# Order of weight-chunk loads on the sync queue around the feed-forward phase and the hand-over to the next attention phase

A Trainium2 kernel in raw Bass, reviewed for correctness before it was run.

## The reference

~~~python
import math
import jax, jax.numpy as jnp
from jax import lax
import numpy as np
D_MODEL = 1024
BATCH = 1
SEQ = 2048
DEPTH = 1
D_S5 = 256
S5_GROUP = 16
S5_GROUPS = D_S5 // S5_GROUP
S5_STATE = 64
D_RG = 256
RG_BLOCKS = 8
RG_BLOCK = D_RG // RG_BLOCKS
RG_CONV = 4
RG_C = 8.0
N_HEADS = 8
N_KV_HEADS = 2
HEAD_DIM = 64
D_ATTN = N_HEADS * HEAD_DIM
KV_DIM = N_KV_HEADS * HEAD_DIM
Q_PER_KV = N_HEADS // N_KV_HEADS
IDX_HEADS = 8
IDX_DIM = 64
TOPK_MAX = 256
Q_BLOCK = 128
D_MIX = D_S5 + D_RG + D_ATTN
ROPE_THETA = 10000.0
D_FF = -(-8 * D_MODEL // (3 * 256)) * 256
D_PLE = 256
ALPHA = (2.0 * DEPTH) ** 0.25
BETA = (8.0 * DEPTH) ** -0.25
LN_EPS = 1e-5
IN_SIZES = (D_S5, D_RG, D_RG, D_ATTN, KV_DIM, KV_DIM, IDX_HEADS * IDX_DIM, IDX_DIM, IDX_HEADS)
N_IN = sum(IN_SIZES)
kernel_name = "hybrid_s5_rglru_dsa_deepnorm"
def _split_points():
    pts, acc = [], 0
    for s in IN_SIZES[:-1]:
        acc += s
        pts.append(acc)
    return pts
def layer_norm(x, g, b):
    xf = x.astype(jnp.float32)
    mu = jnp.mean(xf, axis=-1, keepdims=True)
    var = jnp.mean(jnp.square(xf - mu), axis=-1, keepdims=True)
    return ((xf - mu) * lax.rsqrt(var + LN_EPS) * g + b).astype(x.dtype)
def rope_tables(positions, dim):
    inv = ROPE_THETA ** (-jnp.arange(0, dim, 2, dtype=jnp.float32) / dim)
    ang = positions.astype(jnp.float32)[..., None] * inv
    return jnp.cos(ang)[:, :, None, :], jnp.sin(ang)[:, :, None, :]
def rope(x, cos, sin):
    cos = cos.astype(x.dtype)
    sin = sin.astype(x.dtype)
    x1, x2 = jnp.split(x, 2, axis=-1)
    return jnp.concatenate([x1 * cos - x2 * sin, x2 * cos + x1 * sin], axis=-1)
def _complex_linear_combine(e1, e2):
    a1r, a1i, b1r, b1i = e1
    a2r, a2i, b2r, b2i = e2
    ar = a2r * a1r - a2i * a1i
    ai = a2r * a1i + a2i * a1r
    br = a2r * b1r - a2i * b1i + b2r
    bi = a2r * b1i + a2i * b1r + b2i
    return ar, ai, br, bi
def _real_linear_combine(e1, e2):
    a1, b1 = e1
    a2, b2 = e2
    return a2 * a1, a2 * b1 + b2
def s5_mixer(u, lam_re, lam_im, log_step, b_re, b_im, c_re, c_im, d_skip, w_glu, b_glu):
    bsz, L, _ = u.shape
    uf = u.astype(jnp.float32)
    ug = uf.reshape(bsz, L, S5_GROUPS, S5_GROUP)
    lr = lam_re.astype(jnp.float32)
    li = lam_im.astype(jnp.float32)
    step = jnp.exp(log_step.astype(jnp.float32))[:, None]
    mag = jnp.exp(lr * step)
    ar = mag * jnp.cos(li * step)
    ai = mag * jnp.sin(li * step)
    den = lr * lr + li * li
    nr, ni = ar - 1.0, ai
    cr = (nr * lr + ni * li) / den
    ci = (ni * lr - nr * li) / den
    br = b_re.astype(jnp.float32)
    bi = b_im.astype(jnp.float32)
    bbr = cr[..., None] * br - ci[..., None] * bi
    bbi = cr[..., None] * bi + ci[..., None] * br
    bu_r = jnp.einsum('blgc,gpc->blgp', ug, bbr)
    bu_i = jnp.einsum('blgc,gpc->blgp', ug, bbi)
    a_r = jnp.broadcast_to(ar, bu_r.shape)
    a_i = jnp.broadcast_to(ai, bu_r.shape)
    _, _, xr, xi = lax.associative_scan(_complex_linear_combine, (a_r, a_i, bu_r, bu_i), axis=1)
    y = (jnp.einsum('blgp,gcp->blgc', xr, c_re.astype(jnp.float32))
         - jnp.einsum('blgp,gcp->blgc', xi, c_im.astype(jnp.float32)))
    y = y.reshape(bsz, L, D_S5) + d_skip.astype(jnp.float32) * uf
    y = jax.nn.gelu(y)
    y = y * jax.nn.sigmoid(y @ w_glu.astype(jnp.float32) + b_glu.astype(jnp.float32))
    return y.astype(u.dtype)
def rglru_mixer(xr, gate, conv_w, conv_b, wa, ba, wx, bx, lam):
    bsz, L, _ = xr.shape
    xpad = jnp.pad(xr, ((0, 0), (RG_CONV - 1, 0), (0, 0)))
    xc = conv_b
    for k in range(RG_CONV):
        xc = xc + conv_w[k] * xpad[:, k:k + L]
    xb = xc.reshape(bsz, L, RG_BLOCKS, RG_BLOCK)
    r = jax.nn.sigmoid(jnp.einsum('blhi,hij->blhj', xb, wa).reshape(bsz, L, D_RG) + ba)
    ig = jax.nn.sigmoid(jnp.einsum('blhi,hij->blhj', xb, wx).reshape(bsz, L, D_RG) + bx)
    log_a = -RG_C * r.astype(jnp.float32) * jax.nn.softplus(-lam.astype(jnp.float32))
    a = jnp.exp(log_a)
    mult = jnp.sqrt(-jnp.expm1(2.0 * log_a))
    bvals = mult * (ig * xc).astype(jnp.float32)
    _, h = lax.associative_scan(_real_linear_combine, (a, bvals), axis=1)
    return h.astype(xr.dtype) * jax.nn.gelu(gate)
def dsa_mixer(q, k, v, qi, ki, wi, positions):
    bsz, L, _ = q.shape
    q = q.reshape(bsz, L, N_HEADS, HEAD_DIM)
    k = k.reshape(bsz, L, N_KV_HEADS, HEAD_DIM)
    v = v.reshape(bsz, L, N_KV_HEADS, HEAD_DIM)
    qi = qi.reshape(bsz, L, IDX_HEADS, IDX_DIM)
    cos, sin = rope_tables(positions, HEAD_DIM)
    q = rope(q, cos, sin)
    k = rope(k, cos, sin)
    qi = rope(qi, cos, sin)
    ki = rope(ki[:, :, None, :], cos, sin)[:, :, 0]
    top = min(TOPK_MAX, L // 4)
    nblk = L // Q_BLOCK
    q_b = q.reshape(bsz, nblk, Q_BLOCK, N_KV_HEADS, Q_PER_KV, HEAD_DIM).transpose(1, 0, 2, 3, 4, 5)
    qi_b = qi.reshape(bsz, nblk, Q_BLOCK, IDX_HEADS, IDX_DIM).transpose(1, 0, 2, 3, 4)
    wi_b = wi.reshape(bsz, nblk, Q_BLOCK, IDX_HEADS).transpose(1, 0, 2, 3)
    key_pos = jnp.arange(L)
    idx_scale = (IDX_HEADS * IDX_DIM) ** -0.5
    att_scale = HEAD_DIM ** -0.5
    def block(args):
        blk, qb, qib, wib = args
        t = blk * Q_BLOCK + jnp.arange(Q_BLOCK)
        causal = key_pos[None, :] <= t[:, None]
        rel = jax.nn.relu(jnp.einsum('bthd,bsd->bths', qib, ki).astype(jnp.float32))
        score = jnp.einsum('bths,bth->bts', rel, wib.astype(jnp.float32)) * idx_scale
        score = jnp.where(causal[None], score, -jnp.inf)
        _, idx = lax.top_k(score, top)
        valid = idx <= t[None, :, None]
        k_sel = jax.vmap(lambda kk, ii: kk[ii])(k, idx)
        v_sel = jax.vmap(lambda vv, ii: vv[ii])(v, idx)
        logits = jnp.einsum('btgrd,btkgd->btgrk', qb, k_sel).astype(jnp.float32) * att_scale
        logits = jnp.where(valid[:, :, None, None, :], logits, -jnp.inf)
        probs = jax.nn.softmax(logits, axis=-1).astype(v.dtype)
        o = jnp.einsum('btgrk,btkgd->btgrd', probs, v_sel)
        return o.reshape(bsz, Q_BLOCK, D_ATTN)
    out = lax.map(block, (jnp.arange(nblk), q_b, qi_b, wi_b))
    return out.transpose(1, 0, 2, 3).reshape(bsz, L, D_ATTN)
def setup_inputs(seed: int = 0) -> dict:
    key = jax.random.key(seed)
    ks = iter(jax.random.split(key, 48))
    f32 = jnp.float32
    def nrm(shape, scale):
        return scale * jax.random.normal(next(ks), shape, f32)
    x = nrm((BATCH, SEQ, D_MODEL), 1.0)
    p = nrm((DEPTH, BATCH, SEQ, D_PLE), 1.0)
    offs = jax.random.randint(next(ks), (BATCH, 1), 0, 4096, dtype=jnp.int32)
    positions = (offs + jnp.arange(SEQ, dtype=jnp.int32)[None, :]).astype(jnp.int32)
    ln_emb_g = 1.0 + nrm((D_MODEL,), 0.02)
    ln_emb_b = nrm((D_MODEL,), 0.02)
    w_in = nrm((DEPTH, D_MODEL, N_IN), D_MODEL ** -0.5)
    s5_lam_re = -0.5 + nrm((DEPTH, S5_GROUPS, S5_STATE), 0.01)
    s5_lam_im = math.pi * jnp.arange(S5_STATE, dtype=f32) + nrm((DEPTH, S5_GROUPS, S5_STATE), 0.01)
    s5_log_step = jax.random.uniform(next(ks), (DEPTH, S5_GROUPS), f32, math.log(1e-3), math.log(1e-1))
    s5_b_re = nrm((DEPTH, S5_GROUPS, S5_STATE, S5_GROUP), (2 * S5_GROUP) ** -0.5)
    s5_b_im = nrm((DEPTH, S5_GROUPS, S5_STATE, S5_GROUP), (2 * S5_GROUP) ** -0.5)
    s5_c_re = nrm((DEPTH, S5_GROUPS, S5_GROUP, S5_STATE), S5_STATE ** -0.5)
    s5_c_im = nrm((DEPTH, S5_GROUPS, S5_GROUP, S5_STATE), S5_STATE ** -0.5)
    s5_d = nrm((DEPTH, D_S5), 1.0)
    s5_w_glu = nrm((DEPTH, D_S5, D_S5), D_S5 ** -0.5)
    s5_b_glu = nrm((DEPTH, D_S5), 0.02)
    rg_conv_w = nrm((DEPTH, RG_CONV, D_RG), RG_CONV ** -0.5)
    rg_conv_b = nrm((DEPTH, D_RG), 0.02)
    rg_wa = nrm((DEPTH, RG_BLOCKS, RG_BLOCK, RG_BLOCK), RG_BLOCK ** -0.5)
    rg_ba = nrm((DEPTH, D_RG), 0.02)
    rg_wx = nrm((DEPTH, RG_BLOCKS, RG_BLOCK, RG_BLOCK), RG_BLOCK ** -0.5)
    rg_bx = nrm((DEPTH, D_RG), 0.02)
    a_c = jax.random.uniform(next(ks), (DEPTH, D_RG), f32, 0.9, 0.999)
    a0 = a_c ** (1.0 / RG_C)
    rg_lam = jnp.log(a0) - jnp.log1p(-a0)
    w_out = nrm((DEPTH, D_MIX, D_MODEL), BETA * D_MIX ** -0.5)
    ln1_g = 1.0 + nrm((DEPTH, D_MODEL), 0.02)
    ln1_b = nrm((DEPTH, D_MODEL), 0.02)
    ffn_w_up = nrm((DEPTH, D_MODEL, 2 * D_FF), D_MODEL ** -0.5)
    ffn_w_down = nrm((DEPTH, D_FF, D_MODEL), BETA * D_FF ** -0.5)
    ple_w_gate = nrm((DEPTH, D_MODEL, D_MODEL), D_MODEL ** -0.5)
    ple_w_proj = nrm((DEPTH, D_PLE, D_MODEL), BETA * D_PLE ** -0.5)
    ln2_g = 1.0 + nrm((DEPTH, D_MODEL), 0.02)
    ln2_b = nrm((DEPTH, D_MODEL), 0.02)
    return {
        "x": x, "p": p, "positions": positions,
        "ln_emb_g": ln_emb_g, "ln_emb_b": ln_emb_b, "w_in": w_in,
        "s5_lam_re": s5_lam_re, "s5_lam_im": s5_lam_im, "s5_log_step": s5_log_step,
        "s5_b_re": s5_b_re, "s5_b_im": s5_b_im, "s5_c_re": s5_c_re, "s5_c_im": s5_c_im,
        "s5_d": s5_d, "s5_w_glu": s5_w_glu, "s5_b_glu": s5_b_glu,
        "rg_conv_w": rg_conv_w, "rg_conv_b": rg_conv_b, "rg_wa": rg_wa, "rg_ba": rg_ba,
        "rg_wx": rg_wx, "rg_bx": rg_bx, "rg_lam": rg_lam,
        "w_out": w_out, "ln1_g": ln1_g, "ln1_b": ln1_b,
        "ffn_w_up": ffn_w_up, "ffn_w_down": ffn_w_down,
        "ple_w_gate": ple_w_gate, "ple_w_proj": ple_w_proj,
        "ln2_g": ln2_g, "ln2_b": ln2_b,
    }
def reference(x, p, positions, ln_emb_g, ln_emb_b, w_in,
              s5_lam_re, s5_lam_im, s5_log_step, s5_b_re, s5_b_im, s5_c_re, s5_c_im,
              s5_d, s5_w_glu, s5_b_glu,
              rg_conv_w, rg_conv_b, rg_wa, rg_ba, rg_wx, rg_bx, rg_lam,
              w_out, ln1_g, ln1_b, ffn_w_up, ffn_w_down, ple_w_gate, ple_w_proj,
              ln2_g, ln2_b):
    pts = _split_points()
    h = layer_norm(x, ln_emb_g, ln_emb_b)
    for i in range(DEPTH):
        proj = h @ w_in[i]
        u_s5, x_rg, g_rg, q, k, v, qi, ki, wi = jnp.split(proj, pts, axis=-1)
        y_s5 = s5_mixer(u_s5, s5_lam_re[i], s5_lam_im[i], s5_log_step[i], s5_b_re[i], s5_b_im[i],
                        s5_c_re[i], s5_c_im[i], s5_d[i], s5_w_glu[i], s5_b_glu[i])
        y_rg = rglru_mixer(x_rg, g_rg, rg_conv_w[i], rg_conv_b[i], rg_wa[i], rg_ba[i],
                           rg_wx[i], rg_bx[i], rg_lam[i])
        y_at = dsa_mixer(q, k, v, qi, ki, wi, positions)
        mix = jnp.concatenate([y_s5, y_rg, y_at], axis=-1) @ w_out[i]
        h = layer_norm(ALPHA * h + mix, ln1_g[i], ln1_b[i])
        gate_up = h @ ffn_w_up[i]
        g_ff, u_ff = jnp.split(gate_up, 2, axis=-1)
        ffn = (jax.nn.silu(g_ff) * u_ff) @ ffn_w_down[i]
        ple = jax.nn.sigmoid(h @ ple_w_gate[i]) * (p[i] @ ple_w_proj[i])
        h = layer_norm(ALPHA * h + ffn + ple, ln2_g[i], ln2_b[i])
    return h
_drawn_inputs = setup_inputs
def setup_inputs(seed=0):
    import zlib
    import numpy as np
    out = dict(_drawn_inputs(seed))
    spreads = {}
    factors = {'ln_emb_g': 2.824,
     's5_lam_re': 64.0,
     's5_lam_im': 64.0,
     's5_log_step': 64.0,
     's5_b_re': 64.0,
     's5_b_im': 64.0,
     's5_c_re': 64.0,
     's5_c_im': 64.0,
     's5_b_glu': 64.0,
     'rg_conv_b': 3.605,
     'rg_ba': 28.691,
     'rg_bx': 29.082,
     'ln1_g': 2.817,
     'ln1_b': 2.762,
     'ln2_g': 7.652,
     'ln2_b': 8.021}
    for name, (base, spread) in spreads.items():
        noise = np.random.default_rng([zlib.crc32(name.encode()), seed]).standard_normal(out[name].shape)
        drawn = base * np.exp(spread * noise) if base else spread * noise
        out[name] = __import__('jax').numpy.asarray(drawn.astype(out[name].dtype))
    for name, factor in factors.items():
        out[name] = (out[name] * factor).astype(out[name].dtype)
    return out
~~~

## The kernel before

This version deadlocked:

~~~text
DeadlockException: Deadlock detected!
simulate(): machine quiescent with 19 timeline(s) still parked — deadlock:
  core 0 I-11019: parked on SemWait { wait: SyncWait { sync_type: semaphore, id: 181, ant_name: Some("down_added"), wait_mode: sem_ge_imm, wait_value: Some(45), wait_reg: None }, receive_overhead_ns: 7 }
  core 0 I-11020: parked on DeviceAcquire { device: Engine { engine: DVE, component: WAIT_STAGE }, role: OTHER, parts: DeviceParts { mask: 65535, mode: 0 } }
  core 0 I-11022: parked on DeviceAcquire { device: Engine { engine: DVE, component: WAIT_STAGE }, role: OTHER, parts: DeviceParts { mask: 65535, mode: 0 } }
  core 0 I-11023: parked on DeviceAcquire { device: Engine { engine: DVE, component: WAIT_STAGE }, role: OTHER, parts: DeviceParts { mask: 65535, mode: 0 } }
  core 0 I-11025: parked on DeviceAcquire { device: Engine { engine: DVE, component: WAIT_STAGE }, role: OTHER, parts: DeviceParts { mask: 65535, mode: 0 } }
  core 0 I-11026: parked on DeviceAcquire { device: Engine { engine: DVE, component: WAIT_STAGE }, role: OTHER, parts: DeviceParts { mask: 65535, mode: 0 } }
  core 0 I-11028: parked on DeviceAcquire { device: Engine { engine: DVE, component: WAIT_STAGE }, role: OTHER, parts: DeviceParts { mask: 65535, mode: 0 } }
  core 0 I-11029: parked on DeviceAcquire { device: Engine { engine: DVE, component: WAIT_STAGE }, role: OTHER, parts: DeviceParts { mask: 65535, mode: 0 } }
[cut]
~~~

Parts that the change does not touch are left out, as marked.

~~~python
import math
from contextlib import ExitStack
import numpy as np
import concourse.bass as bass
from concourse import mybir
P = 128
D = 1024
SEQ = 2048
SB = 512
NSB = SEQ // SB
R = SB // P
KT = D // P
D_S5, S5_GROUP, S5_GROUPS, S5_STATE = 256, 16, 16, 64
NST = S5_GROUPS * S5_STATE // P
TW = 256
SUBS = SB // TW
STEPS = SUBS * NST
RG_CONV = 4
HEADS, HD, KVH = 8, 64, 2
TOPK = 256
N_IN = 2120
D_FF = 2816
NF = D_FF // P
PARTS = [(0, 2)] + [(f, 4) for f in range(2, NF, 4)]
ACTS = 5
D_PLE = 256
ALPHA = 2.0 ** 0.25
EPS = 1e-5
C_XRG, C_GRG, C_Q, C_K, C_QI, C_KI = 256, 512, 768, 1280, 1536, 2048
UNIT = 512
SLOTS = 3
CH = 1024
MARK = -3.4e38
NEG = -3.0e38
BIG = 1.0e30
TWO_PI = 2 * math.pi
MAGIC = 12582912.0
GELU_C, GELU_K = 0.044715, math.sqrt(2 / math.pi)
# ... lines 39 to 52 left out
SETUP_ANGLES = 22
SETUP_MATRICES = SETUP_ANGLES + 47
SETUP_PHASES = SETUP_MATRICES + 2 + 6 * 8
MIX_T = KT + 3 * R
def attend_t(s):
    return sum(HEADS * len(pieces(width(row_tile(s, r)))) + 1 for r in range(R)) + KT
def t_start():
    t, at = 2, {}
    at["mix", 0] = t
    t += MIX_T
    at["att", 0] = t
    t += attend_t(0)
    for s in range(NSB):
        if s + 1 < NSB:
            at["mix", s + 1] = t
            t += MIX_T
        at["ffn", s] = t
        t += D_PLE // P
        if s + 1 < NSB:
            at["att", s + 1] = t
            t += attend_t(s + 1)
    return at
T_AT = t_start()
# ... lines 76 to 84 left out
NORM = norm_calls()
# ... lines 86 to 90 left out
def idx_before(s):
    return before(lambda i: len(idx_jobs(i)), s)
def logit_jobs_of(g):
    return HEADS * len(pieces(width(g)))
def logits_before(g):
    return before(logit_jobs_of, g)
def t_attn(g, h):
    s, r = divmod(g, R)
    t = T_AT["att", s]
    for i in range(r):
        t += HEADS * len(pieces(width(row_tile(s, i)))) + 1
    n = len(pieces(width(g)))
    late = r > 0
    return t - late + h * n + (late and h >= 1)
def t_out(g):
    s, r = divmod(g, R)
    if r + 1 < R:
        return t_attn(g + 1, 0) + len(pieces(width(g + 1)))
    return T_AT["att", s] + attend_t(s) - KT - 1
GROUP_OF = {"q": 0, "kv": 1, "qi": 2}
GROUP_CHUNKS = {"q": 4, "kv": 2, "qi": 4}
SLOT_LIST = ([(kind, c, r) for kind in ("q", "kv", "qi") for c in range(GROUP_CHUNKS[kind]) for r in range(R)]
# ... lines 113 to 123 left out
def s5_step_of(t):
    n, odd = divmod(t, 2)
    return None if odd or n > STEPS + 1 else n
def ffn_steps():
    steps, f = [], 0
    for p, (first, count) in enumerate(PARTS):
        while f < min(first + count + 1, NF):
            steps.append(("up", f))
            f += 1
        steps.append(("down", p))
    return steps
FFN_STEPS = ffn_steps()
def chunk_list():
    def mix(s):
        return ([("cols", c) for at in (C_XRG, 0, C_GRG) for c in (at, at + P)]
                + [("rows", C_Q, k) for k in range(0, KT, 2)]
                + [("kv", k) for k in (0, 4)]
                + [("rows", C_QI, k) for k in range(0, KT, 2)])
    def att(s):
        return [x for c in (0, 1) for x in [("out", c, k) for k in range(0, KT, 2)]
                + [("hT", s, 4 * c + k) for k in (0, 2)]]
    def ffn(s):
        got = [x for c in (0, 1) for x in [("ple_p", c)] + [("ple_g", c, k) for k in range(0, KT, 2)]]
        for kind, i in FFN_STEPS:
            if kind == "up":
                got += [("up", m, i) for m in (0, 1)]
            else:
                first, count = PARTS[i]
                got += [("down", first + a, c) for c in (0, 1) for a in range(0, count, 2)]
        return got
    order, start = [], {}
    def put(kind, s, part):
        start[kind, s] = len(order)
        order.extend(part)
    put("mix", 0, mix(0))
    put("att", 0, att(0))
    for s in range(NSB):
        if s + 1 < NSB:
            put("mix", s + 1, mix(s + 1))
        put("ffn", s, ffn(s))
        if s + 1 < NSB:
            put("att", s + 1, att(s + 1))
    return order, start
CHUNKS, CHUNK_AT = chunk_list()
IS_SPLIT = [c[0] in ("out", "ple_g", "up", "down") for c in CHUNKS]
SPLITS = [n for n, split in enumerate(IS_SPLIT) if split]
SPLIT_OF = {n: m for m, n in enumerate(SPLITS)}
def splits_until(n):
    return sum(IS_SPLIT[:n + 1])
def part_of(f):
    return next(p for p, (first, count) in enumerate(PARTS) if f < first + count)
DOWN_JOBS = len(PARTS) * 2 * R
def trunk_kernel(nc, x, p, positions, ln_emb_g, ln_emb_b, w_in,
# ... lines 177 to 184 left out
    ALU = mybir.AluOpType
    ACT = mybir.ActivationFunctionType
    X_AXIS = mybir.AxisListType.X
    with ExitStack() as ctx:
        def sb(name, shape, dt=f32):
            return ctx.enter_context(nc.sbuf_tensor(name, shape, dt))
        def sb_pair(name, shape):
            with nc.sbuf_tensor(name, shape, f32) as whole:
                pass
            return whole, sb(name + "_parts", shape, f32r)
        def sem(name):
            return ctx.enter_context(nc.semaphore(name))
        ring = sb("ring", [P, SLOTS, CH])
        pairs = sb("pairs", [P, SLOTS, 2, CH], f32r)
        arena, arena_parts = sb_pair("arena", [P, 18, UNIT])
        rows = sb("rows", [P, R, D])
# ... lines 201 to 244 left out
        spare = phase_parts[:, :, :, :].rearrange("p i c t -> p i (c t)")
        act_pair = [[spare[:, 2 * i + m, :] if i < 4 else arena_parts[:, 16 + m, :] for i in range(ACTS)]
                    for m in (0, 1)]
        mix_pair = [[spare[:, 4 * m + k, :] if k < 4 else mixT_parts[:, k - 4 * m, :] for k in range(KT)]
                    for m in (0, 1)]
        relu_buf = [arena[:, 16, :], arena[:, 17, :], work[:, 6, :]]
# ... lines 251 to 281 left out
        bank = [ctx.enter_context(nc.psum_tensor(f"bank{i}", [P, 512], f32)) for i in range(8)]
# ... lines 283 to 290 left out
        p_loaded = sem("p_loaded")
        chunk_loaded = [sem(f"chunk_loaded{i}") for i in range(SLOTS)]
        chunk_used = sem("chunk_used")
        split_high, split_low = sem("split_high"), sem("split_low")
# ... lines 295 to 300 left out
        rstd_done, normed = sem("rstd_done"), sem("normed")
        turned, turned_taken = sem("turned"), sem("turned_taken")
        feat_ready, feat_taken = sem("feat_ready"), sem("feat_taken")
        proj_ready, proj_taken = sem("proj_ready"), sem("proj_taken")
# ... lines 305 to 317 left out
        logit_ready, logit_taken = sem("logit_ready"), sem("logit_taken")
        max_ready, exp_done, pv_done = sem("max_ready"), sem("exp_done"), sem("pv_done")
        inv_done, o_normed = sem("inv_done"), sem("o_normed")
        mixed_ready, mixed_taken = sem("mixed_ready"), sem("mixed_taken")
        pp_ready, pp_taken = sem("pp_ready"), sem("pp_taken")
        pg_ready, pg_taken, ple_half, ple_done = sem("pg_ready"), sem("pg_taken"), sem("ple_half"), sem("ple_done")
        up_ready, up_taken = sem("up_ready"), sem("up_taken")
        act_one, act_half, act_high, act_done = sem("act_one"), sem("act_half"), sem("act_high"), sem("act_done")
        down_ready, down_taken, down_added = sem("down_ready"), sem("down_taken"), sem("down_added")
        out_scaled, out_done = sem("out_scaled"), sem("out_done")
        ctx.enter_context(nc.allow_non_contiguous_dma(reason="constants of a few hundred elements"))
        block = ctx.enter_context(nc.Block())
        @block.sync
        def _(sp):
            def chunk_src(c):
                kind = c[0]
                w = w_in[0]
                if kind == "cols":
                    return w[:, c[1]:c[1] + P].rearrange("(k p) n -> p k n", p=P), (KT, P)
                if kind == "rows":
                    return w[c[2] * P:(c[2] + 2) * P, c[1]:c[1] + 512].rearrange("(k p) n -> p k n", p=P), (2, 512)
                if kind == "kv":
                    return w[c[1] * P:(c[1] + 4) * P, C_K:C_QI].rearrange("(k p) n -> p k n", p=P), (4, 256)
                if kind == "hT":
                    return h_spill[c[1], :, c[2]:c[2] + 2, :], (2, 512)
                if kind == "ple_p":
                    return ple_w_proj[0][:, c[1] * 512:(c[1] + 1) * 512].rearrange("(k p) n -> p k n", p=P), (2, 512)
                if kind == "up":
                    return ffn_w_up[0][:, c[1] * D_FF + c[2] * P:c[1] * D_FF + (c[2] + 1) * P].rearrange(
                        "(k p) n -> p k n", p=P), (KT, P)
                if kind == "down":
                    return ffn_w_down[0][c[1] * P:(c[1] + 2) * P, c[2] * 512:(c[2] + 1) * 512].rearrange(
                        "(k p) n -> p k n", p=P), (2, 512)
                w = {"out": w_out, "ple_g": ple_w_gate}[kind][0]
                return w[c[2] * P:(c[2] + 2) * P, c[1] * 512:(c[1] + 1) * 512].rearrange(
                    "(k p) n -> p k n", p=P), (2, 512)
            def load(n):
                c = CHUNKS[n]
                slot = n % SLOTS
                if n >= SLOTS:
                    last = n - SLOTS
                    if IS_SPLIT[last]:
                        sp.wait_ge(split_low, splits_until(last))
                    else:
                        sp.wait_ge(chunk_used, last + 2)
                if c[0] == "hT":
                    sp.wait_ge(h_spilled, 16 * (c[1] + 1))
                src, (k, w) = chunk_src(c)
                dst = ring[:, slot, 0:k * w].rearrange("p (k n) -> p k n", k=k)
                sp.dma_start(dst, src).then_inc(chunk_loaded[slot], 16)
            def x_load(s):
                if s:
                    sp.wait_ge(turned, T_AT["att", s - 1] + attend_t(s - 1))
                for r in range(R):
                    g = row_tile(s, r)
                    sp.dma_start(rows[:, r, :], x[0, g * P:(g + 1) * P, :]).then_inc(x_loaded[r], 16)
            def mix_in(s):
                first = CHUNK_AT["mix", s]
                x_load(s)
                sp.wait_ge(mixed_ready, 2 * R * s)
                sp.wait_ge(phase_spilled, 16)
                sp.dma_start(phase[:, :, :, :], phase_spill).then_inc(phase_loaded, 16)
                for n in range(first, first + 6):
                    load(n)
                sp.wait_ge(turned_taken, T_AT["mix", s] + KT)
                sp.dma_start(h_spill[s], hT).then_inc(h_spilled, 16)
                for n in range(first + 6, first + 16):
                    load(n)
            def attend(s):
                first = CHUNK_AT["att", s]
                for n in range(first, first + 12):
                    load(n)
            def feed_forward(s):
                if s + 1 < NSB:
                    sp.wait_ge(y_taken, 4 * (s + 2))
                else:
                    sp.wait_ge(turned, T_AT["att", s] + attend_t(s))
                sp.dma_start(p_rows, p[0, 0, s * SB:(s + 1) * SB, :].rearrange("(r p) n -> p r n", p=P)
                             ).then_inc(p_loaded, 16)
                first = CHUNK_AT["ffn", s]
                last = CHUNK_AT["att", s + 1] if s + 1 < NSB else len(CHUNKS)
                for n in range(first, last):
                    load(n)
                for r in range(R):
                    g = row_tile(s, r)
                    sp.wait_ge(out_done, g + 1)
                    sp.dma_start(out[0, g * P:(g + 1) * P, :], rows[:, r, :]).then_inc(out_stored, 16)
            x_load(0)
            sp.dma_start(pos_i[:, :], positions[0].rearrange("(g p) -> p g", p=P)).then_inc(const_loaded, 16)
            for dst, src in ((ln_gb[:, 0, :], ln_emb_g), (ln_gb[:, 1, :], ln_emb_b),
                             (ln_gb[:, 2, :], ln1_g[0]), (ln_gb[:, 3, :], ln1_b[0]),
                             (s5c[:, 0, :], s5_lam_re[0].rearrange("g p -> (g p)")),
                             (s5c[:, 1, :], s5_lam_im[0].rearrange("g p -> (g p)")),
                             (d_col[:, :], s5_d[0]), (bglu_col[:, :], s5_b_glu[0]),
                             (rgc[:, 0, :], rg_conv_b[0]), (rgc[:, 1, :], rg_ba[0]),
                             (rgc[:, 2, :], rg_bx[0]), (rgc[:, 3, :], rg_lam[0])):
                sp.dma_start(dst, src.rearrange("(k p) -> p k", p=P)).then_inc(const_loaded, 16)
            for a in (0, 1):
                sp.dma_start(s5c[64 * a:64 * a + 64, 2, :],
                             s5_log_step[0].rearrange("(i a) -> a i", a=2)[a].partition_broadcast(64)
                             ).then_inc(const_loaded, 16)
            for k in range(RG_CONV):
                sp.dma_start(conv_w[:, :, k], rg_conv_w[0][k].rearrange("(c p) -> p c", p=P)
                             ).then_inc(const_loaded, 16)
            sp.dma_start(w_glu[:, :, :], s5_w_glu[0].rearrange("(k p) n -> p k n", p=P)).then_inc(const_loaded, 16)
            sp.dma_start(w_tail[:, :, :], w_in[0][:, C_KI:N_IN].rearrange("(k p) n -> p k n", p=P)
                         ).then_inc(const_loaded, 16)
            sp.dma_start(g2[:, :], ln2_g[0].partition_broadcast(P)).then_inc(const_loaded, 16)
            sp.dma_start(b2[:, :], ln2_b[0].partition_broadcast(P)).then_inc(const_loaded, 16)
            sp.wait_ge(blocks_zeroed, 4)
            for i, src in enumerate((s5_b_re, s5_b_im)):
                for a in (0, 1):
                    sp.dma_start(
                        blk_b[i][64 * a:64 * a + 64, :].rearrange("p (i a c) -> p i a c", i=NST, a=2)[:, :, a, :],
                        src[0].rearrange("(i a) p c -> a p i c", a=2)[a]).then_inc(blocks_loaded, 16)
            for i, src in enumerate((s5_c_re, s5_c_im)):
                for j in range(4):
                    for a in (0, 1):
                        q = 32 * j + 16 * a
                        sp.dma_start(
                            blk_c[i][q:q + 16, :].rearrange("c (t n) -> c t n", t=2)[:, :, 64 * a:64 * a + 64],
                            src[0].rearrange("(t j a) c p -> j a c t p", j=4, a=2)[j, a]).then_inc(blocks_loaded, 16)
            for i, src in enumerate((rg_wa, rg_wx)):
                for j in range(4):
                    sp.dma_start(w_gates[32 * j:32 * j + 32, i, :, 32 * j:32 * j + 32],
                                 src[0].rearrange("(c j) m n -> j m c n", j=4)[j]).then_inc(blocks_loaded, 16)
            first = CHUNK_AT["mix", 0]
            for n in range(first, first + SLOTS):
                load(n)
            sp.wait_ge(dve_setup, SETUP_PHASES)
            sp.dma_start(phase_spill, phase[:, :, :, :]).then_inc(phase_spilled, 16)
            for n in range(first + SLOTS, first + 6):
                load(n)
            sp.wait_ge(turned_taken, T_AT["mix", 0] + KT)
            sp.dma_start(h_spill[0], hT).then_inc(h_spilled, 16)
            for n in range(first + 6, first + 16):
                load(n)
            attend(0)
            for s in range(NSB):
                if s + 1 < NSB:
                    mix_in(s + 1)
                feed_forward(s)
                if s + 1 < NSB:
                    attend(s + 1)
            sp.wait_ge(out_stored, 16 * SEQ // P)
            sp.wait_ge(h_spilled, 16 * NSB)
        CONSTS = 1 + 12 + 2 + RG_CONV + 2 + 2
        BLOCKS = 4 + 16 + 8
        @block.gpsimd
        def _(pool):
            def norm(call):
                n = NORM[call]
# ... lines 470 to 473 left out
            def rope(s, j):
# ... lines 475 to 477 left out
                if grp:
                    pool.wait_ge(turned, T_AT["mix", s] + KT + (grp - 1) * R + r + 1)
                dst = roped[r]
                if grp == 0:
# ... lines 482 to 485 left out
                elif grp == 1:
                    pool.tensor_tensor(dst[:, 0:192], rope_a[:, 0:192], rope_b[:, 0:192], ALU.add)
                    pool.tensor_tensor(dst[:, 192:256], rope_a[:, 128:192], rope_b[:, 128:192],
                                       ALU.add).then_inc(rope_done, 1)
                else:
                    pool.tensor_tensor(dst, rope_a, rope_b, ALU.add).then_inc(rope_done, 1)
            splits = [0]
            def split_until(n):
                for m in range(splits[0], splits_until(n)):
                    pool.wait_ge(split_high, m + 1)
                    high, low = pairs[:, m % SLOTS, 0, :], pairs[:, m % SLOTS, 1, :]
                    pool.tensor_tensor(low, ring[:, SPLITS[m] % SLOTS, :], high.bitcast(f32), ALU.subtract
                                       ).then_inc(split_low, 1)
                    splits[0] = m + 1
            def split_h1(s):
                pool.wait_ge(turned_taken, T_AT["att", s] + attend_t(s))
                for k in range(KT):
                    pool.tensor_copy(h1_pair[0][:, k, :], h1T[:, k, :]).then_inc(h1_split, 1)
# ... lines 504 to 530 left out
            def mix_in(s):
# ... lines 532 to 557 left out
                if s:
                    pool.wait_ge(proj_ready, 3 * R * (s + 1))
                    pool.wait_ge(h_spilled, 16 * (s + 1))
                    split_h1(s - 1)
                    split_until(CHUNK_AT["ffn", s - 1] + 1)
                done = idx_before(s)
                for r in range(R):
                    g = row_tile(s, r)
                    w, at = width(g), score_at(s, r)
                    if selects(g):
                        done += logit_jobs_of(g)
                        pool.wait_ge(idx_summed, done)
                        pool.affine_select(out=scores[:, at + w - P:at + w], in_=scores[:, at + w - P:at + w],
                                           compare_op=ALU.is_ge, fill=NEG, base=0, pattern=[[-1, P]],
                                           channel_multiplier=1).then_inc(causal_done, 1)
                    else:
                        pool.wait_ge(gl_pool, 4 * (s + 1))
                        pool.wait_ge(rg_dve, 6 * (s + 1))
# ... lines 576 to 580 left out
            def attend(s):
                c0 = CHUNK_AT["att", s]
                for k in range(4):
                    pool.wait_ge(mix_high, 8 * s + k + 1)
# ... lines 585 to 597 left out
            def feed_forward(s):
                c0 = CHUNK_AT["ffn", s]
                if s + 1 == NSB:
                    split_until(c0 + 1)
                    split_h1(s)
                for c in (0, 1):
                    split_until(c0 + (11 if c else 6))
                    for r in range(R):
                        n = 2 * R * s + R * c + r
# ... lines 607 to 672 left out
        def _(scalar):
            def take(t, dst, src, **kw):
                scalar.wait_ge(turned, t + 1)
                scalar.activation(dst, src, **kw).then_inc(turned_taken, 1)
            splits = [0]
            def split_until(n):
                for m in range(splits[0], splits_until(n)):
                    c = SPLITS[m]
                    scalar.wait_ge(chunk_loaded[c % SLOTS], 16 * (c // SLOTS + 1))
                    if m >= SLOTS:
                        scalar.wait_ge(chunk_used, SPLITS[m - SLOTS] + 2)
                    scalar.activation(pairs[:, m % SLOTS, 0, :], ring[:, c % SLOTS, :], ACT.Copy
                                      ).then_inc(split_high, 1)
                    splits[0] = m + 1
# ... lines 687 to 691 left out
            def mix_in(s):
                t0 = T_AT["mix", s]
                norm_turned(t0, hT, 0)
                for m in range(6):
# ... lines 696 to 723 left out
                for slot in SLOT_LIST:
# ... lines 725 to 733 left out
                    elif grp == 1:
                        take(t, keysT[:, :, g * P:(g + 1) * P], src[:, 0:2, :], func=ACT.Copy)
                    else:
                        take(t, qiT[:, :, r * P:(r + 1) * P], src, func=ACT.Copy)
                scalar.wait_ge(gl_pool, 4 * s + 3)
# ... lines 739 to 743 left out
                if s:
                    split_until(CHUNK_AT["ffn", s - 1] + 1)
                n = idx_before(s)
                for r, h, a, w in idx_jobs(s):
# ... lines 748 to 753 left out
            def attend(s):
                if s:
                    scalar.wait_ge(act_done, NF * s)
                def out_turned(g):
# ... lines 758 to 763 left out
                    scalar.activation(mixT_parts[:, 4:8, r * P:(r + 1) * P],
                                      o_turned[g % 2].rearrange("p (j q) -> p j q", j=4), ACT.Copy
                                      ).then_inc(mix_high, 1)
                c0 = CHUNK_AT["att", s]
                scalar.wait_ge(rg_dve, 6 * (s + 1))
                scalar.wait_ge(gl_pool, 4 * (s + 1))
# ... lines 770 to 793 left out
                for c in (0, 1):
                    split_until(c0 + (9 if c else 7))
                    for r in range(R):
                        n = 2 * R * s + R * c + r
# ... lines 798 to 802 left out
                if s + 1 == NSB:
                    split_until(CHUNK_AT["ffn", s] + 1)
                norm_turned(T_AT["att", s] + attend_t(s) - KT, h1T, 2)
            def feed_forward(s):
                for k in range(D_PLE // P):
                    t = T_AT["ffn", s] + k
                    take(t, pT[:, k, :], tbank[t % 2][:, :], func=ACT.Copy)
                c0 = CHUNK_AT["ffn", s]
                for c in (0, 1):
                    split_until(c0 + (7 if c else 2))
                    for r in range(R):
                        n = 2 * R * s + R * c + r
# ... lines 815 to 817 left out
                        scalar.activation(half_pp[r], bank[4 + n % 2][:, :], ACT.Copy, scale=0.5
                                          ).then_inc(pp_taken, 1)
                    split_until(c0 + (11 if c else 6))
                    for r in range(R):
                        n = 2 * R * s + R * c + r
# ... lines 823 to 875 left out
            take(0, bT[:, :, :, :], tbank[0][:, :].rearrange("p (m t q) -> p m t q", m=2, t=2), func=ACT.Copy)
            scalar.wait_ge(turned, 2)
            scalar.activation(cT[:, 0, :, :], tbank[1][:, 0:256].rearrange("p (i c) -> p i c", c=32), ACT.Copy)
            scalar.activation(cT[:, 1, :, :], tbank[1][:, 256:512].rearrange("p (i c) -> p i c", c=32), ACT.Copy,
# ... lines 880 to 890 left out
        def _(dve):
# ... lines 892 to 967 left out
            def mix_in(s):
# ... lines 969 to 972 left out
                for k in range(RG_CONV):
                    for c in (0, 1):
                        src = xr_t[:, c, k:k + 512]
                        if k == 0:
                            ins = dve.tensor_scalar(conv_t[:, c, :], src, conv_w[:, c, 0:1], rgc[:, 0, c:c + 1],
                                                    ALU.mult, ALU.add)
                        else:
                            dve.wait_ge(conv_done, n - 1)
                            ins = dve.scalar_tensor_tensor(conv_t[:, c, :], src, conv_w[:, c, k:k + 1],
# ... lines 982 to 1023 left out
                for r, h, a, w in idx_jobs(s):
# ... lines 1025 to 1028 left out
                    if h == 0:
                        if n == idx_before(s):
                            dve.wait_ge(rg_dve, 6 * (s + 1))
                        dve.tensor_scalar(part, src, wh, None, ALU.mult).then_inc(idx_summed, 1)
                    else:
                        dve.wait_ge(idx_summed, n + 1 - len(pieces(width(row_tile(s, r)))))
                        dve.scalar_tensor_tensor(part, src, wh, part, ALU.mult, ALU.add).then_inc(idx_summed, 1)
                    n += 1
# ... lines 1037 to 1057 left out
            def causal_before(g):
                return sum(1 if selects(i) else 2 for i in range(g))
            def attend(s):
                def logits(g, h):
                    n = HEADS * g + h
                    w, at = width(g), score_at(*divmod(g, R))
                    job = logits_before(g) + h * len(pieces(w))
                    if n >= 2:
                        g2_, h2_ = divmod(n - 2, HEADS)
                        dve.wait_ge(turned, t_attn(g2_, h2_) + len(pieces(width(g2_))))
                    for i, (a, pw) in enumerate(pieces(w)):
                        dve.wait_ge(logit_ready, job + 1)
# ... lines 1070 to 1074 left out
                    if n >= 2:
                        dve.wait_ge(exp_done, n - 1)
                    dve.tensor_reduce(neg_max[:, n % 2:n % 2 + 1], part_max[:, n % 2, 0:len(pieces(w))], X_AXIS,
                                      ALU.max, negate=True).then_inc(max_ready, 1)
                def normalise(g):
# ... lines 1080 to 1083 left out
                    if g % R >= 2:
                        dve.wait_ge(turned, t_out(g - 2) + 1)
                    dve.tensor_tensor(o_rows[g % 2].rearrange("p (h d) -> p h d", h=HEADS),
                                      bank[4 + g % 2][:, :].rearrange("p (h d) -> p h d", h=HEADS),
# ... lines 1088 to 1201 left out
        def _(pe):
            def arrived(n, k, w):
                if IS_SPLIT[n]:
                    m = SPLIT_OF[n]
                    pe.wait_ge(split_low, m + 1)
                    return [pairs[:, m % SLOTS, i, 0:k * w].rearrange("p (k n) -> p k n", k=k) for i in (0, 1)]
                pe.wait_ge(chunk_loaded[n % SLOTS], 16 * (n // SLOTS + 1))
                return ring[:, n % SLOTS, 0:k * w].rearrange("p (k n) -> p k n", k=k)
            def product(dst, left, right, start, stop):
                first = pe.matmul(dst, left[0], right[0], start=start, stop=False)
                pe.matmul(dst, left[0], right[1], start=False, stop=False)
                return first, pe.matmul(dst, left[1], right[0], start=False, stop=stop)
            def turn(t, blocks):
                if t >= 2:
                    pe.wait_ge(turned_taken, t - 1)
                for i, src in enumerate(blocks):
                    ins = pe.transpose(tbank[t % 2][:, i * P:(i + 1) * P], src, ident[:, :])
                ins.then_inc(turned, 1)
            def norm_turn(call, t0):
                pe.wait_ge(normed, R * (NORM[call] + 1))
# ... lines 1222 to 1245 left out
            def mix_in(s):
                t0 = T_AT["mix", s]
                norm_turn(("emb", s), t0)
                c0 = CHUNK_AT["mix", s]
                for m in range(6):
                    n = 10 * s + m
# ... lines 1252 to 1272 left out
                for t, slot in enumerate(SLOT_LIST):
                    kind, part, r = slot
                    if kind in GROUP_OF:
# ... lines 1276 to 1281 left out
                        c = c0 + 6 + {"q": 0, "kv": 4, "qi": 6}[kind] + part
                        nk, wide = (4, 256) if kind == "kv" else (2, 512)
                        w = arrived(c, nk, wide)
                        for i in range(nk):
# ... lines 1286 to 1302 left out
                    if j is not None:
                        pe.wait_ge(rope_done, 3 * R * s + j + 1)
                        blocks = 2 if R <= j < 2 * R else 4
                        turn(t0 + KT + j, [roped[j % R][:, i * P:(i + 1) * P] for i in range(blocks)])
                pe.wait_ge(gl_dve, 2 * s + 1)
# ... lines 1308 to 1323 left out
            def attend(s):
                def logits(g, h):
                    q = 64 * (h // 4)
                    r = g % R
                    job = logits_before(g) + h * len(pieces(width(g)))
                    for a, w in pieces(width(g)):
                        if job >= 4:
# ... lines 1331 to 1334 left out
                def values(g, h):
# ... lines 1336 to 1346 left out
                    for i, (a, w) in enumerate(parts):
                        if i + 1 < len(parts):
                            turn_part(i + 1)
                        pe.wait_ge(turned_taken, t + i + 1)
# ... lines 1351 to 1359 left out
                if s:
                    pe.wait_ge(down_taken, DOWN_JOBS * s)
                    pe.wait_ge(up_taken, 3 * NF * s)
                else:
                    pe.wait_ge(proj_taken, 3 * R)
                    pe.wait_ge(glu_taken, 2)
                order = [(row_tile(s, r), h) for r in range(R) for h in range(HEADS)]
                logits(*order[0])
                for i, (g, h) in enumerate(order):
                    if i + 1 < len(order):
                        logits(*order[i + 1])
                    values(g, h)
                    if h == 0 and g % R:
                        out_turn(g - 1)
                out_turn(row_tile(s, R - 1))
                c0 = CHUNK_AT["att", s]
                pe.wait_ge(logit_taken, logits_before(row_tile(s, R)))
                pe.wait_ge(turned_taken, t_out(row_tile(s, R - 1)) + 1)
                pe.wait_ge(mix_low, 8 * (s + 1))
                for c in (0, 1):
                    for q in range(4):
                        w = arrived(c0, 2, 512)
                        for r in range(R):
                            if c and q == 0:
                                pe.wait_ge(mixed_taken, 2 * R * s + r + 1)
                            for i in (0, 1):
                                k = 2 * q + i
                                first, _ = product(bank[r][:, :], [m[k][:, r * P:(r + 1) * P] for m in mix_pair],
                                                   [m[:, i, :] for m in w], start=(k == 0), stop=False)
                                if r == 0 and i == 0:
                                    first.then_inc(chunk_used, 1)
                        c0 += 1
                    for q in (0, 1):
# ... lines 1393 to 1402 left out
                        c0 += 1
                norm_turn(("one", s), T_AT["att", s] + attend_t(s) - KT)
            def feed_forward(s):
                pe.wait_ge(p_loaded, 16 * (s + 1))
                for k in range(D_PLE // P):
                    turn(T_AT["ffn", s] + k, [p_rows[:, r, k * P:(k + 1) * P] for r in range(R)])
                pe.wait_ge(turned_taken, T_AT["ffn", s] + D_PLE // P)
                c0 = CHUNK_AT["ffn", s]
                if s + 1 < NSB:
                    pe.wait_ge(glu_taken, 2 * (s + 2))
                    pe.wait_ge(idx_taken, idx_before(s + 2))
                else:
                    pe.wait_ge(o_normed, R * (s + 1))
                    pe.wait_ge(mixed_taken, 2 * R * (s + 1))
                for c in (0, 1):
# ... lines 1418 to 1429 left out
                    for q in range(4):
                        w = arrived(c0, 2, 512)
                        for r in range(R):
# ... lines 1433 to 1435 left out
                            for i in (0, 1):
                                k = 2 * q + i
                                if c == 0 and r == 0:
                                    pe.wait_ge(h1_split, 2 * KT * s + KT + k + 1)
                                first, ins = product(bank[r][:, :], [m[:, k, r * P:(r + 1) * P] for m in h1_pair],
                                                     [m[:, i, :] for m in w], start=(k == 0), stop=(k == KT - 1))
                                if r == 0 and i == 0:
                                    first.then_inc(chunk_used, 1)
                            if q == 3:
                                ins.then_inc(pg_ready, 1)
                        c0 += 1
                pe.wait_ge(pp_taken, 2 * R * (s + 1))
                for kind, i in FFN_STEPS:
                    if kind == "up":
# ... lines 1450 to 1452 left out
                        for m in (0, 1):
                            w = arrived(c0, KT, P)
                            for k in range(KT):
                                first, ins = product(bank[4 + 2 * (f % 2) + m][:, :], [t[:, k, :] for t in w],
                                                     [t[:, k, :] for t in h1_pair], start=(k == 0), stop=(k == KT - 1))
                                if k == 0:
                                    first.then_inc(chunk_used, 1)
                            ins.then_inc(up_ready, 1)
                            c0 += 1
                        continue
                    f0, count = PARTS[i]
                    for c in (0, 1):
                        for a in range(0, count, 2):
                            w = arrived(c0, 2, 512)
                            for r in range(R):
                                n = DOWN_JOBS * s + 2 * R * i + R * c + r
                                if a == 0:
                                    if i == 0 and c == 0:
                                        pe.wait_ge(pg_taken, 2 * R * (s + 1))
                                    else:
                                        pe.wait_ge(down_taken, n - R + 1)
                                for k in (a, a + 1):
                                    if r == 0 and c == 0:
                                        pe.wait_ge(act_done, NF * s + f0 + k + 1)
                                    last = k == count - 1 and i < len(PARTS) - 1
                                    first, ins = product(
                                        bank[r][:, :], [t[(f0 + k) % ACTS][:, r * P:(r + 1) * P] for t in act_pair],
                                        [t[:, k - a, :] for t in w], start=(k == 0), stop=last)
                                    if r == 0 and k == a:
                                        first.then_inc(chunk_used, 1)
                                if last:
                                    ins.then_inc(down_ready, 1)
                                if k == count - 1 and i == len(PARTS) - 1:
                                    for k in range(4):
                                        for m in (0, 1):
# ... lines 1488 to 1505 left out
_INS = ["x", "p", "positions", "ln_emb_g", "ln_emb_b", "w_in",
# ... lines 1507 to 1511 left out
def kernel(**inputs):
# ... lines 1513 to 1516 left out
    for name in _INS:
        a = np.ascontiguousarray(inputs[name])
        arrays[f"in_{name}_dram"] = a
        args.append(nc.dram_tensor(f"in_{name}_dram", a.shape, mybir.dt.from_np(a.dtype), kind="ExternalInput").ap())
    out = nc.dram_tensor("out_0_dram", (1, SEQ, D), mybir.dt.float32, kind="ExternalOutput").ap()
    h_spill = nc.dram_tensor("h_spill", (NSB, P, KT, SB), mybir.dt.float32, kind="Internal").ap()
    phase_spill = nc.dram_tensor("phase_spill", (P, NST, 2, TW), mybir.dt.float32, kind="Internal").ap()
# ... lines 1524 to 1527 left out
~~~

## The change

ScalarE and GpSimd split weight chunks into high and low parts a little ahead of the matmuls, so they need some chunks before the phase that consumes them has begun. The sync queue now issues the first two feed-forward chunks before it waits for the `p_rows` buffer. It also issues the first `SLOTS` chunks of the next attention phase before it waits for the output rows, and `attend(s)` resumes after those. For the last block, the `p_rows` load waits only for the attention transposes, not for the norm transposes.

~~~diff
--- before.py
+++ after.py
@@ -384,20 +384,22 @@
                 for n in range(first + 6, first + 16):
                     load(n)
             def attend(s):
                 first = CHUNK_AT["att", s]
-                for n in range(first, first + 12):
+                for n in range(first + (SLOTS if s else 0), first + 12):
                     load(n)
             def feed_forward(s):
+                first = CHUNK_AT["ffn", s]
+                load(first)
+                load(first + 1)
                 if s + 1 < NSB:
                     sp.wait_ge(y_taken, 4 * (s + 2))
                 else:
-                    sp.wait_ge(turned, T_AT["att", s] + attend_t(s))
+                    sp.wait_ge(turned, T_AT["att", s] + attend_t(s) - KT)
                 sp.dma_start(p_rows, p[0, 0, s * SB:(s + 1) * SB, :].rearrange("(r p) n -> p r n", p=P)
                              ).then_inc(p_loaded, 16)
-                first = CHUNK_AT["ffn", s]
-                last = CHUNK_AT["att", s + 1] if s + 1 < NSB else len(CHUNKS)
-                for n in range(first, last):
+                last = CHUNK_AT["att", s + 1] + SLOTS if s + 1 < NSB else len(CHUNKS)
+                for n in range(first + 2, last):
                     load(n)
                 for r in range(R):
                     g = row_tile(s, r)
                     sp.wait_ge(out_done, g + 1)
~~~

## The check

The check is the build for the chip, then a run in the instruction-level simulator with its race detector on. The run must end, and the outputs must be finite and agree with the reference within bounds. The ways it can end:

A. it passes
B. a data race: two accesses to the same memory (SBUF, PSUM or DRAM) that nothing orders, a PSUM bank conflict among them
C. a semaphore race: a wait that different increments can meet, or an increment or clear that is not ordered with a wait and can change what the wait sees
D. deadlock or hang: instructions wait on each other for ever, whether the build finds the cycle, the simulator stops, or the run times out
E. NaN or inf turns up in an output or on the way
F. wrong values: finite, but they differ from the reference by more than the check allows
G. a read of memory that was never written or still holds another tile's data, or an access out of bounds
H. the build refuses the kernel: no space, an operand or instruction that the hardware rules do not allow, or a check of the builder such as low-precision accumulation
I. the chip stops the program with an error

## The review, before the run

**The old stall.** `down_added >= 45` equals 8·5 + 4·1 + 0 + 1, so it is the last down part of block 0, c = 1, r = 0. The sync queue had loaded every ffn chunk and then sat at `sp.wait_ge(out_done, g + 1)`. The visible lookahead, such as `split_until(c0 + (11 if c else 6))`, runs two chunks past the current group. At the end of the ffn that means `att+0` and `att+1`, which the old order loaded only after the output stores. This explains the stall, although ScalarE's ffn tail is hidden.

**The hand-over now.** Call the last four down chunks X0..X3.
- `load(att+0..2)` waits for `split_low` of X1, X2, X3. This is the same ring distance as in earlier parts, which ran.
- Splitting `att+1` needs a free `pairs` slot: `SPLITS[m - SLOTS]` is X2, so X3 must have started on PE. That does not depend on the c = 1 evacuations.
- `att+2` could not be split before attention starts, because it would need `att+0` used. Two chunks is therefore the useful limit, and three are loaded.
- The first three attention chunks are all `out`, so no `h_spilled` wait moves.

**Load coverage.** `attend(0)` still starts at `first`. For s ≥ 1 it starts at `first + SLOTS`, and `feed_forward(s-1)` ends at `CHUNK_AT["att", s] + SLOTS`. Each chunk is loaded exactly once and in order, so `16 * (n // SLOTS + 1)` stays right. For the last block, `splits_until` slices past the end of the list harmlessly.

**Early ffn loads.**
- With s < 3, `load(first)` needs `chunk_used >= first - 1` and `load(first + 1)` needs `>= first`. Both come from the projection matmuls, which do not need `p_rows`.
- `load(first + 2)` needs PE to start the `ple_p` chunk, and PE first waits for `p_loaded`. The `p_rows` DMA is issued before that load, so there is no cycle. A third early load would have closed one.

**Last block.**
- ScalarE runs `split_until(CHUNK_AT["ffn", s] + 1)` before `norm_turned`. The old order waited for the norm transposes before loading that chunk, which was a second cycle.
- Now `load(first)` needs `split_low` of the last `out` chunk. `load(first + 1)` needs the last `hT` chunk started. PE reaches both without ScalarE's norm takes.

**`p_rows` reuse.** This deserves the least trust.
- The wait drops by `KT`, so the DMA may overlap the "one" norm and its transposes. The allocation of `p_rows` is hidden.
- `load(first + 1)` already implies `chunk_used >= first`. PE reaches that only after every attention transpose and after `mix_low >= 8 * (s + 1)`. Score, probability and `o_turned` readers are therefore ordered.
- Only a buffer that the last mixed evacuation or the norm uses as scratch could race. The visible norm path goes through `rows` and `h1T`.
- For s < 3 the `y_taken` wait is kept.

**Ring and pair slots.** A split chunk's slot is reused after `split_low`, and GpSimd's low pass itself follows `split_high`. A plain chunk's slot is reused after the next chunk's first matmul. Each `chunk_loaded` slot has one DMA in flight.

**Output rows.** The stores still follow `out_done`. Rewriting `rows` in the next attention must wait for `out_stored`. That wait is hidden and has not been exercised, because the old run never got this far. If it waited for partial counts of four stores on one semaphore, it could be ambiguous.

**Numerics.** The change alters no arithmetic. High/low products keep three terms. The final norm, block 1 from its attention on, blocks 2 and 3 and the last-block branches run for the first time, so a dormant fault there is the main remaining risk.

Chances: A 58%, B 11%, C 4%, D 13%, E 2%, F 8%, G 2%, H 1%, I 1%.

Forecast: A

## The result

The version passed the check.

## Why

The earlier run stopped at `down_added` with `wait_value: Some(45)`. With `DOWN_JOBS` = 6·2·4 = 48, one count per job makes 45 the job n = 44: block 0, last part, c = 1, r = 0. DVE's later instructions stood behind it.

**Hand-over to the next attention.** In the old sync order, all ffn loads came first, then `sp.wait_ge(out_done, g + 1)`, then the `att` loads. A split of an `att` chunk inside the ffn tail, before block 0's rows were finished, would therefore wait for a load standing behind those rows. ScalarE's tail is left out, so this chain is inferred. It fits the stop at the c = 1 boundary.

Now `last = CHUNK_AT["att", s + 1] + SLOTS` puts three `att` loads before the stores. With X0..X3 the last down chunks, these loads wait for `split_low` of X1, X2 and X3. The high parts of `att+0` and `att+1` wait by `scalar.wait_ge(chunk_used, SPLITS[m - SLOTS] + 2)` for the start of X2 and X3. None of these waits needs `out_done`.

**Each chunk once.** `attend` starts at `first + (SLOTS if s else 0)`, and block 0's attention has no ffn before it. Without the offset, chunks would load twice and `chunk_loaded` would run ahead of `16 * (c // SLOTS + 1)`. With the offset also at s = 0, three chunks would never load.

**Two early ffn loads.** `load(first + 1)` waits at most for `chunk_used` >= `first`, so for the chunk before ffn to start. `load(first + 2)` waits for `first + 1`, so for PE to start the first `ple_p` chunk. PE's `feed_forward` opens with `pe.wait_ge(p_loaded, 16 * (s + 1))`. A third load ahead of the `p_rows` DMA would have made sync wait for PE and PE for sync.

**Last block.** The old lines held a second cycle, which the old run never reached.
- ScalarE, at the end of `attend`, runs `split_until(CHUNK_AT["ffn", s] + 1)` and only then `norm_turned`.
- Sync, in `feed_forward`, waited for `turned` through all KT norm transposes and only then loaded that chunk.
- PE's `turn` allows two transposes before it needs `turned_taken`, which `norm_turned` supplies.

The early loads break the cycle at its chunk. The `- KT` takes away another edge of it: PE's norm transposes no longer hold up the `p_rows` load. By the lines shown, either one would break this cycle; the change makes both.

**`p_rows` with the weaker wait.** Before ffn of the last block stand two `hT` chunks, so `load(first + 1)` waits for the last of them to start. PE reaches it after `pe.wait_ge(turned_taken, t_out(row_tile(s, R - 1)) + 1)` and `pe.wait_ge(mix_low, 8 * (s + 1))`. The attention transposes are then already taken, and the lowered `turned` value is already met. Which memory `p_rows` shares is left out. In the run that passed, the race detector reported no conflict on it.

**Ring slots.** `load` itself is unchanged. A split chunk frees its slot at `split_low`, a plain one when the next chunk's first matmul is done.

**Not settled.** No run shows either half of the change alone, so whether the hand-over loads without the early ffn loads would finish is not run. The waits that protect `rows` from the stores are left out. That they hold rests on the pass alone.

## On a chip

A chip run would have other DMA and engine timings; the orderings traced here rest on semaphores in the code, but those on left-out lines are covered only by this one simulated run. The Trainium skill's "DMA: Bandwidth & Descriptors" warns that DMAs in flight on one semaphore can fill each other's count; each `chunk_loaded` slot has one load in flight, while the partial waits on `out_stored`, if any, are not shown. How closely a chip's f32r products match the simulated ones rests on nothing shown.

## The review in hindsight

The forecast was right. The deciding step was to count both limits of the lookahead: ring slots through `split_low` and `pairs` slots through `chunk_used`. That gave two `att` chunks splittable before attention starts, with three loaded.

The review also found the last-block cycle from the code alone, which the earlier run could not show because it stopped in block 0. It saw too that a third early ffn load would have closed a new cycle through `p_loaded`.

One step is stated too firmly. "This explains the stall" leans on ScalarE's ffn tail, which is left out; the printed wait fits it but does not prove it. The review says in the same sentence that the tail is hidden.

It gave `p_rows` the least trust. Its own count showed that `load(first + 1)` already covers the lowered `turned` wait in the last block, so what stayed open was the memory that `p_rows` shares, as the review says.

## What to carry to other kernels

When several engines prefetch from one ordered load queue, list for each load what it waits for, and for each consumer how many chunks ahead it asks before it releases what the queue waits for. A wait for finished outputs must not stand in the queue before a chunk that the producer of those outputs already wants. When loads move earlier, count how many can move before one needs a consumer that is itself blocked on a later DMA of the same queue. After a deadlock, look in the branches that the stopped run never reached for the same shape.
